# Sharing the last expert-value step between the tensor and vector engines, with reordered start-up loads, an earlier first layer norm and finer output stores

A Trainium2 kernel in raw Bass, reviewed for correctness before it was run.

## The reference

~~~python
import math
import jax, jax.numpy as jnp
from jax import lax
import numpy as np
D_MODEL = 2048
BATCH = 1
SEQ = 256
DEPTH = 1
CHUNK = 64
N_META = 16
SSD_D_INNER = 2048
SSD_HEADDIM = 64
SSD_HEADS = SSD_D_INNER // SSD_HEADDIM
SSD_GROUPS = 8
SSD_STATE = 128
SSD_CONV = 4
SSD_XBC = SSD_D_INNER + 2 * SSD_GROUPS * SSD_STATE
CF_WIDTH = 2048
CF_CONV = 31
PEER_HEADS = 8
PEER_NKEYS = 128
PEER_EXPERTS = PEER_NKEYS * PEER_NKEYS
PEER_DKEY = 256
PEER_TOPK = 16
PEER_BLOCK = 128
OFF_Z = SSD_D_INNER
OFF_XBC = OFF_Z + SSD_XBC
OFF_DT = OFF_XBC + SSD_HEADS
OFF_CF = OFF_DT + 2 * CF_WIDTH
IN_COLS = OFF_CF + 2 * D_MODEL
LN_EPS = 1e-5
DN_ALPHA = (2.0 * DEPTH) ** 0.25
DN_BETA = (8.0 * DEPTH) ** -0.25
kernel_name = "hybrid_ssd_conformer_peer_block"
def layer_norm(x, g, b):
    xf = x.astype(jnp.float32)
    mu = jnp.mean(xf, -1, keepdims=True)
    var = jnp.mean(jnp.square(xf - mu), -1, keepdims=True)
    return ((xf - mu) * lax.rsqrt(var + LN_EPS) * g.astype(jnp.float32) + b.astype(jnp.float32)).astype(x.dtype)
def causal_dwconv(x, w, b):
    k = w.shape[0]
    xp = jnp.pad(x, ((0, 0), (k - 1, 0), (0, 0)))
    y = lax.conv_general_dilated(xp, w.astype(x.dtype)[:, None, :], window_strides=(1,), padding='VALID',
                                 dimension_numbers=('NWC', 'WIO', 'NWC'), feature_group_count=x.shape[-1])
    return y + b.astype(x.dtype)
def gated_rmsnorm(y, z, w):
    yf = (y.astype(jnp.float32) * jax.nn.silu(z.astype(jnp.float32)))
    shp = yf.shape
    yg = yf.reshape(shp[:-1] + (SSD_GROUPS, shp[-1] // SSD_GROUPS))
    yg = yg * lax.rsqrt(jnp.mean(yg * yg, -1, keepdims=True) + LN_EPS)
    return (yg.reshape(shp) * w.astype(jnp.float32)).astype(z.dtype)
def ssd_chunked(xh, dt, a, bm, cm):
    bsz, L, H, P = xh.shape
    G, N = bm.shape[-2], bm.shape[-1]
    R = H // G
    nc = L // CHUNK
    x = (xh * dt[..., None]).reshape(bsz, nc, CHUNK, G, R, P)
    da = (dt * a).reshape(bsz, nc, CHUNK, G, R)
    bm = bm.reshape(bsz, nc, CHUNK, G, N)
    cm = cm.reshape(bsz, nc, CHUNK, G, N)
    cs = jnp.cumsum(da, axis=2)
    mask = jnp.tril(jnp.ones((CHUNK, CHUNK), dtype=bool))[:, :, None, None]
    seg = cs[:, :, :, None] - cs[:, :, None, :]
    decay = jnp.exp(jnp.where(mask, seg, -jnp.inf))
    scores = jnp.einsum('bcign,bcjgn->bcijg', cm, bm)
    y_diag = jnp.einsum('bcijgr,bcjgrp->bcigrp', scores[..., None] * decay, x)
    xd = x * jnp.exp(cs[:, :, -1:] - cs)[..., None]
    states = jnp.einsum('bcjgn,bcjgrp->bcgrpn', bm, xd)
    chunk_decay = jnp.exp(cs[:, :, -1])
    def step(h, inp):
        s, d = inp
        return h * d[..., None, None] + s, h
    h0 = jnp.zeros((bsz, G, R, P, N), dtype=states.dtype)
    _, prev = lax.scan(step, h0, (jnp.swapaxes(states, 0, 1), jnp.swapaxes(chunk_decay, 0, 1)))
    prev = jnp.swapaxes(prev, 0, 1)
    y_off = jnp.einsum('bcign,bcgrpn->bcigrp', cm, prev) * jnp.exp(cs)[..., None]
    return (y_diag + y_off).reshape(bsz, L, H, P)
def mixer(u, w_in, ssd_conv_w, ssd_conv_b, ssd_dt_bias, ssd_a_log, ssd_d, ssd_norm_w, ssd_out,
          cf_dw_w, cf_dw_b, cf_ln_g, cf_ln_b, cf_out, w_o):
    bsz, L, _ = u.shape
    proj = u @ w_in
    z, xbc, dt_raw, cf_in, gate_raw = jnp.split(proj, [OFF_Z, OFF_XBC, OFF_DT, OFF_CF], axis=-1)
    xbc = jax.nn.silu(causal_dwconv(xbc, ssd_conv_w, ssd_conv_b)).astype(jnp.float32)
    xs, bm, cm = jnp.split(xbc, [SSD_D_INNER, SSD_D_INNER + SSD_GROUPS * SSD_STATE], axis=-1)
    xs = xs.reshape(bsz, L, SSD_HEADS, SSD_HEADDIM)
    bm = bm.reshape(bsz, L, SSD_GROUPS, SSD_STATE)
    cm = cm.reshape(bsz, L, SSD_GROUPS, SSD_STATE)
    dt = jax.nn.softplus(dt_raw.astype(jnp.float32) + ssd_dt_bias.astype(jnp.float32))
    a = -jnp.exp(ssd_a_log.astype(jnp.float32))
    pad = (-L) % CHUNK
    padl = lambda t: jnp.pad(t, ((0, 0), (pad, 0)) + ((0, 0),) * (t.ndim - 2))
    y = ssd_chunked(padl(xs), padl(dt), a, padl(bm), padl(cm))[:, pad:]
    y = y + ssd_d.astype(jnp.float32)[:, None] * xs
    y = gated_rmsnorm(y.reshape(bsz, L, SSD_D_INNER), z, ssd_norm_w)
    y_ssd = y @ ssd_out
    c_val, c_gate = jnp.split(cf_in, 2, axis=-1)
    c = c_val * jax.nn.sigmoid(c_gate)
    c = causal_dwconv(c, cf_dw_w, cf_dw_b)
    c = jax.nn.silu(layer_norm(c, cf_ln_g, cf_ln_b))
    y_cf = c @ cf_out
    g_ssd, g_cf = jnp.split(jax.nn.sigmoid(gate_raw), 2, axis=-1)
    return (g_ssd * y_ssd + g_cf * y_cf) @ w_o
def peer(xf, peer_wq, peer_keys, peer_u, peer_v):
    T = xf.shape[0]
    q = (xf @ peer_wq).reshape(T, PEER_HEADS, 2, PEER_DKEY // 2)
    s = jnp.einsum('thsk,shnk->thsn', q, peer_keys).astype(jnp.float32)
    top_s, top_i = lax.top_k(s, PEER_TOPK)
    cand_s = top_s[:, :, 0, :, None] + top_s[:, :, 1, None, :]
    cand_i = top_i[:, :, 0, :, None] * PEER_NKEYS + top_i[:, :, 1, None, :]
    best_s, best_j = lax.top_k(cand_s.reshape(T, PEER_HEADS, PEER_TOPK * PEER_TOPK), PEER_TOPK)
    idx = jnp.take_along_axis(cand_i.reshape(T, PEER_HEADS, PEER_TOPK * PEER_TOPK), best_j, axis=-1)
    gate = jax.nn.softmax(best_s, axis=-1)
    tp = (-T) % PEER_BLOCK
    nb = (T + tp) // PEER_BLOCK
    xb = jnp.pad(xf, ((0, tp), (0, 0))).reshape(nb, PEER_BLOCK, D_MODEL)
    ib = jnp.pad(idx, ((0, tp), (0, 0), (0, 0))).reshape(nb, PEER_BLOCK, PEER_HEADS, PEER_TOPK)
    gb = jnp.pad(gate, ((0, tp), (0, 0), (0, 0))).reshape(nb, PEER_BLOCK, PEER_HEADS, PEER_TOPK)
    def block(args):
        xt, it, gt = args
        ue = peer_u[it]
        act = jax.nn.gelu(jnp.einsum('td,thkd->thk', xt, ue).astype(jnp.float32), approximate=False) * gt
        ve = peer_v[it]
        return jnp.einsum('thk,thkd->td', act.astype(ve.dtype), ve)
    out = lax.map(block, (xb, ib, gb)).reshape(nb * PEER_BLOCK, D_MODEL)
    return out[:T].astype(xf.dtype)
def setup_inputs(seed: int = 0) -> dict:
    key = jax.random.key(seed)
    ks = jax.random.split(key, 26)
    f32 = jnp.float32
    nrm = lambda k, shp, sc: jax.random.normal(k, shp, f32) * sc
    dt0 = jnp.exp(jax.random.uniform(ks[6], (DEPTH, SSD_HEADS), f32) * (math.log(0.1) - math.log(0.001)) + math.log(0.001))
    return {
        "x": nrm(ks[0], (BATCH, SEQ, D_MODEL), 1.0),
        "meta": nrm(ks[1], (N_META, D_MODEL), 1.0),
        "ln0_g": 1.0 + nrm(ks[2], (D_MODEL,), 0.02),
        "ln0_b": nrm(ks[3], (D_MODEL,), 0.02),
        "w_in": nrm(ks[4], (DEPTH, D_MODEL, IN_COLS), D_MODEL ** -0.5),
        "ssd_conv_w": nrm(ks[5], (DEPTH, SSD_CONV, SSD_XBC), SSD_CONV ** -0.5),
        "ssd_conv_b": nrm(ks[7], (DEPTH, SSD_XBC), 0.01),
        "ssd_dt_bias": dt0 + jnp.log(-jnp.expm1(-dt0)),
        "ssd_a_log": jnp.log(jax.random.uniform(ks[8], (DEPTH, SSD_HEADS), f32, 1.0, 16.0)),
        "ssd_d": 1.0 + nrm(ks[9], (DEPTH, SSD_HEADS), 0.1),
        "ssd_norm_w": 1.0 + nrm(ks[10], (DEPTH, SSD_D_INNER), 0.02),
        "ssd_out": nrm(ks[11], (DEPTH, SSD_D_INNER, D_MODEL), SSD_D_INNER ** -0.5),
        "cf_dw_w": nrm(ks[12], (DEPTH, CF_CONV, CF_WIDTH), CF_CONV ** -0.5),
        "cf_dw_b": nrm(ks[13], (DEPTH, CF_WIDTH), 0.01),
        "cf_ln_g": 1.0 + nrm(ks[14], (DEPTH, CF_WIDTH), 0.02),
        "cf_ln_b": nrm(ks[15], (DEPTH, CF_WIDTH), 0.02),
        "cf_out": nrm(ks[16], (DEPTH, CF_WIDTH, D_MODEL), CF_WIDTH ** -0.5),
        "w_o": nrm(ks[17], (DEPTH, D_MODEL, D_MODEL), DN_BETA * D_MODEL ** -0.5),
        "ln1_g": 1.0 + nrm(ks[18], (DEPTH, D_MODEL), 0.02),
        "ln1_b": nrm(ks[19], (DEPTH, D_MODEL), 0.02),
        "peer_wq": nrm(ks[20], (DEPTH, D_MODEL, PEER_HEADS * PEER_DKEY), D_MODEL ** -0.5),
        "peer_keys": nrm(ks[21], (DEPTH, 2, PEER_HEADS, PEER_NKEYS, PEER_DKEY // 2), (PEER_DKEY // 2) ** -0.5),
        "peer_u": nrm(ks[22], (DEPTH, PEER_EXPERTS, D_MODEL), D_MODEL ** -0.5),
        "peer_v": nrm(ks[23], (DEPTH, PEER_EXPERTS, D_MODEL), DN_BETA),
        "ln2_g": 1.0 + nrm(ks[24], (DEPTH, D_MODEL), 0.02),
        "ln2_b": nrm(ks[25], (DEPTH, D_MODEL), 0.02),
    }
def reference(x, meta, ln0_g, ln0_b, w_in, ssd_conv_w, ssd_conv_b, ssd_dt_bias, ssd_a_log, ssd_d,
              ssd_norm_w, ssd_out, cf_dw_w, cf_dw_b, cf_ln_g, cf_ln_b, cf_out, w_o, ln1_g, ln1_b,
              peer_wq, peer_keys, peer_u, peer_v, ln2_g, ln2_b):
    bsz = x.shape[0]
    h = jnp.concatenate([jnp.broadcast_to(meta[None].astype(x.dtype), (bsz, N_META, D_MODEL)), x], axis=1)
    h = layer_norm(h, ln0_g, ln0_b)
    for l in range(DEPTH):
        m = mixer(h, w_in[l], ssd_conv_w[l], ssd_conv_b[l], ssd_dt_bias[l], ssd_a_log[l], ssd_d[l],
                  ssd_norm_w[l], ssd_out[l], cf_dw_w[l], cf_dw_b[l], cf_ln_g[l], cf_ln_b[l], cf_out[l], w_o[l])
        h = layer_norm(DN_ALPHA * h + m, ln1_g[l], ln1_b[l])
        f = peer(h.reshape(-1, D_MODEL), peer_wq[l], peer_keys[l], peer_u[l], peer_v[l]).reshape(h.shape)
        h = layer_norm(DN_ALPHA * h + f, ln2_g[l], ln2_b[l])
    return h[:, N_META:]
_drawn_inputs = setup_inputs
def setup_inputs(seed=0):
    import zlib
    import numpy as np
    out = dict(_drawn_inputs(seed))
    spreads = {}
    factors = {'ssd_conv_b': 3.233,
     'ssd_norm_w': 2.884,
     'cf_dw_b': 3.59,
     'cf_ln_g': 3.374,
     'cf_ln_b': 3.373,
     'ln2_g': 2.84,
     'ln2_b': 2.73}
    for name, (base, spread) in spreads.items():
        noise = np.random.default_rng([zlib.crc32(name.encode()), seed]).standard_normal(out[name].shape)
        drawn = base * np.exp(spread * noise) if base else spread * noise
        out[name] = __import__('jax').numpy.asarray(drawn.astype(out[name].dtype))
    for name, factor in factors.items():
        out[name] = (out[name] * factor).astype(out[name].dtype)
    return out
~~~

## The kernel before

This version passed the check below.

Parts that the change does not touch are left out, as marked.

~~~python
from contextlib import ExitStack
import concourse.bass as bass
from concourse import mybir
from concourse.alu_op_type import AluOpType as ALU
ACT = mybir.ActivationFunctionType
AX = mybir.AxisListType
F32 = mybir.dt.float32
U32 = mybir.dt.uint32
F32R = mybir.dt.float32r
P = 128
D = 2048
SEQ, META = 256, 16
L = META + SEQ
KT = D // P
SW = 256
NS = D // SW
GROUPS, HEADS, HPG, HD = 8, 32, 4, 64
KC, KF = 4, 31
XBC = D + 2 * GROUPS * P
OFF_XBC = D
OFF_DT = OFF_XBC + XBC
OFF_VAL = OFF_DT + HEADS
OFF_CGATE = OFF_VAL + D
OFF_GSSD = OFF_CGATE + D
OFF_GCF = OFF_GSSD + D
CHUNKS = [(0, META), (META, META + P), (META + P, L)]
PH, NK, TOPK = 8, 128, 16
NT = SEQ // P
EPS = 1e-5
ALPHA = 2.0 ** 0.25
LOW = -3.0e38
UNITS = 4
KU = KT // UNITS
S_GROUP = 1
S_SSD = S_GROUP + 5 * GROUPS
S_CF = S_SSD + 2 * NS
S_WO = S_CF + 2 * NS
S_WQ = S_WO + NS
S_END = S_WQ + NS
TOPK_STEPS = 17
UB = 4
LN_X, LN_META, LN_H1, LN_OUT = (0, 2), 1, 3, 5
def build(nc, A, out):
# ... lines 44 to 47 left out
    with ExitStack() as ctx:
        def sb(name, shape, dt=F32):
            return ctx.enter_context(nc.sbuf_tensor(name, shape, dt))
# ... lines 51 to 54 left out
        def sem(name):
            return ctx.enter_context(nc.semaphore(name))
# ... lines 57 to 114 left out
        mix1 = rflat.rearrange("p (a b) -> p a b", a=KT)
        gflat = gain[:, :, :].rearrange("p a b -> p (a b)")
        cT = gflat.rearrange("p (a b) -> p a b", a=KT)
        csq = mem_a[:, 0:KT * SEQ].rearrange("p (a b) -> p a b", a=KT)
# ... lines 119 to 122 left out
        cand2 = mem_a[:, 1024:1536].rearrange("p (t a) -> p t a", t=2)
        hot = mem_a[:, 1536:2048].rearrange("p (t k i) -> p t k i", t=2, k=TOPK)
        topv = mem_a[:, 2048:2112].rearrange("p (a b) -> p a b", a=4)
        topif = mem_a[:, 2112:2176].rearrange("p (a b) -> p a b", a=4)
# ... lines 127 to 131 left out
        pick = mem_a[:, 2432:2496].rearrange("p (s a b) -> p s a b", s=2, a=2)
        scs = [mem_a[:, 2560 + 512 * i:3072 + 512 * i].rearrange("p (a b) -> p a b", a=4) for i in range(2)]
        keysT = mem_a[:, 3584:5632].rearrange("p (a b) -> p a b", a=2 * PH)
        keyrow = mem_a[:, 5632:7680].rearrange("p (a b) -> p a b", a=2 * PH)
        gates = route[:, 0:256].rearrange("p (a b) -> p a b", b=TOPK)
        idx = route[:, 256:544].rearrange("p (a b) -> p a b", b=TOPK).bitcast(U32)
        dots, gel, wgt, ixu, ixv = (route[:, 544 + 32 * i:576 + 32 * i].rearrange("p (a b) -> p a b", a=2)
                                    for i in range(5))
        ixu, ixv = ixu.bitcast(U32), ixv.bitcast(U32)
        gsum, grec = route[:, 704:706], route[:, 706:708]
        ubuf = [gflat[:, 0:D], gflat[:, D:2 * D], mem_a[:, 5632:5632 + D], spare[:, :]]
        vbuf = [mem_b[:, D * i:D * (i + 1)] for i in range(UB)]
        diag = [rinv[:, i // 2, i % 2 * P:(i % 2 + 1) * P] for i in range(4)]
        ps = ctx.enter_context(nc.psum_tensor("ps", [P, 8, 512], F32))
        T0, T1, T2, T3 = (ps[:, 4 + i, :] for i in range(4))
        x_loaded = [sem(f"x_loaded{i}") for i in range(NT)]
        meta_loaded, gain_loaded, param_loaded, keys_loaded = (sem(n) for n in (
            "meta_loaded", "gain_loaded", "param_loaded", "keys_loaded"))
        raw_loaded = [sem(f"raw_loaded{i}") for i in range(UNITS)]
        c_cols_loaded = [sem(f"c_cols_loaded{i}") for i in range(UNITS)]
        hi_ready, lo_ready, unit_done = sem("hi_ready"), sem("lo_ready"), sem("unit_done")
        u_loaded = [sem(f"u_loaded{i}") for i in range(UB)]
        v_loaded = [sem(f"v_loaded{i}") for i in range(UB)]
        const_step, const_ready = sem("const_step"), sem("const_ready")
        vec_step, gated = sem("vec_step"), sem("gated")
        var_ready, sd_done, ln_done = sem("var_ready"), sem("sd_done"), sem("ln_done")
        turned, turned_hi, turned_lo = sem("turned"), sem("turned_hi"), sem("turned_lo")
        rel_ready, w_ready, tabs_ready = sem("rel_ready"), sem("w_ready"), sem("tabs_ready")
        x1_ready, ex_ready, alog_ready, ecl_ready = (sem(n) for n in ("x1_ready", "ex_ready", "alog_ready", "ecl_ready"))
        tabs_done, tabs_copied, proj_copied = sem("tabs_done"), sem("tabs_copied"), sem("proj_copied")
        r_ready, csb_done, seg_ready, ecs_ready, exp_ready = (sem(n) for n in (
            "r_ready", "csb_done", "seg_ready", "ecs_ready", "exp_ready"))
        conv_ready, xg_ready, xpose_done, score_done = (sem(n) for n in (
            "conv_ready", "xg_ready", "xpose_done", "score_done"))
        xtm_ready, btm_ready, mt_ready, state_done, s_ready = (sem(n) for n in (
            "xtm_ready", "btm_ready", "mt_ready", "state_done", "s_ready"))
        y_done, v_ready, sq_ready, nsum_done, nsd_ready, ynorm_ready = (sem(n) for n in (
            "y_done", "v_ready", "sq_ready", "nsum_done", "nsd_ready", "ynorm_ready"))
        glu_ready = sem("glu_ready")
        sg_ready, mix_ready = sem("sg_ready"), sem("mix_ready")
        cf_ready, mean_done, cen_ready, csq_ready, cvar_done, csd_ready, cn_ready, silu_ready, c_ready = (sem(n) for n in (
            "cf_ready", "mean_done", "cen_ready", "csq_ready", "cvar_done", "csd_ready", "cn_ready", "silu_ready",
            "c_ready"))
        m_ready = sem("m_ready")
        res_ready, res_turned, res_copied = sem("res_ready"), sem("res_turned"), sem("res_copied")
        q_copied, sc_done, sc_copied, topk_done = (sem(n) for n in ("q_copied", "sc_done", "sc_copied", "topk_done"))
        gexp_in, topk_step, weight_step = sem("gexp_in"), sem("topk_step"), sem("weight_step")
        ix_staged, u_used, v_used, gelu_ready, wgt_ready, diag_ready = (sem(n) for n in (
            "ix_staged", "u_used", "v_used", "gelu_ready", "wgt_ready", "diag_ready"))
        stored, waited = sem("stored"), sem("waited")
        block = ctx.enter_context(nc.Block())
        TURN_X = 3
        TURN_META = TURN_X + 4
        TURN_KEYS = TURN_X + 4 * NT + 1
        TURN_H1 = TURN_KEYS + 4
        TURN_END = TURN_H1 + 4 * NT
        WITH_LO = [*range(TURN_X, TURN_KEYS), *range(TURN_H1, TURN_END)]
        def turn_x(t, q):
            return TURN_X + 5 * t + q
        def turn_h1(t, q):
            return TURN_H1 + 2 * q + t
        def bank(i):
            return ps[:, 4 + i % 4, :]
        def slab_done(eng, s):
            eng.wait_ge(unit_done, s * UNITS + UNITS)
        def run_steps(eng, step):
            step(0, 0, 0, None, True, True)
            step(1, 1, 0, 0, True, True)
            with eng.Fori(1, PH // 2 - 1) as i:
                step(i * 2, 0, 0, 0, True, True)
                step(i * 2 + 1, 1, 0, 0, True, True)
            step(PH - 2, 0, 0, 0, False, True)
            step(PH - 1, 1, 0, 0, False, False)
            step(PH, 0, 1, 0, False, False)
            step(PH + 1, 1, 1, 1, False, False)
            with eng.Fori(PH // 2 + 1, PH) as i:
                step(i * 2, 0, 1, 1, False, False)
                step(i * 2 + 1, 1, 1, 1, False, False)
            step(2 * PH, 0, None, 1, False, False)
        def settle(eng):
            eng.sem_inc(waited, 1)
        @block.sync
        def _(sp):
            def load_x(t):
                sp.dma_start(rows[:, t, :], x[t * P:(t + 1) * P, :]).then_inc(x_loaded[t], 16)
            def load_gain(g, b, gain_=gain):
                for i, r in enumerate((g, b)):
                    sp.dma_start(gain_[:, i, :], r.partition_broadcast(P)).then_inc(gain_loaded, 16)
            load_x(0)
            sp.dma_start(meta_t, meta).then_inc(meta_loaded, 16)
            load_gain(A["ln0_g"], A["ln0_b"])
            load_x(1)
            at = 0
            for r, n in (("ssd_conv_b", 32), ("ssd_norm_w", 16), ("cf_dw_b", 16), ("cf_ln_g", 16), ("cf_ln_b", 16)):
                sp.dma_start(prow[at:at + n, :], A[r][0].rearrange("(t p) -> t p", p=P)).then_inc(param_loaded, 16)
                at += n
            for k in range(KC):
                sp.dma_start(convrow[32 * k:32 * k + 32, :],
                             A["ssd_conv_w"][0, k].rearrange("(t p) -> t p", p=P)).then_inc(param_loaded, 16)
            sp.dma_start(cfrow, A["cf_dw_w"][0].rearrange("k (t p) -> (k t) p", p=P).rearrange(
                "(a r) p -> r a p", r=124)).then_inc(param_loaded, 16)
            sp.dma_start(head[:, 0:1], A["ssd_dt_bias"][0].rearrange("(h o) -> h o", o=1)).then_inc(param_loaded, 16)
            sp.dma_start(head[:, 1:2], A["ssd_a_log"][0].rearrange("(h o) -> h o", o=1)).then_inc(param_loaded, 16)
            d2 = A["ssd_d"][0].rearrange("(t u) -> u t", u=2)
            with nc.allow_non_contiguous_dma(reason="32 values"):
                for u in range(2):
                    sp.dma_start(dcol[HD * u:HD * u + HD, :],
                                 d2[u:u + 1, :].to_broadcast([HD, KT])).then_inc(param_loaded, 16)
            def unit_rows(w, q, at, n):
                return w[q * KU * P:(q + 1) * KU * P, ds(at, n)].rearrange("(k p) n -> p k n", p=P)
            def load(s, w, at):
                for q in range(UNITS):
                    if not (isinstance(s, int) and s == 0):
                        sp.wait_ge(lo_ready, s * UNITS + (q + 1 - UNITS))
                        settle(sp)
                    sp.dma_start(raw[q][:, :, :], unit_rows(w, q, at, SW)).then_inc(raw_loaded[q], 16)
            def load_bc(s, g):
                for q in range(UNITS):
                    sp.wait_ge(lo_ready, s * UNITS + (q + 1 - UNITS))
                    settle(sp)
                    sp.dma_start(raw[q][:, :, 0:P], unit_rows(w_in, q, g * P + OFF_XBC + D, P)).then_inc(
                        raw_loaded[q], 16)
                    sp.dma_start(raw[q][:, :, P:SW], unit_rows(w_in, q, g * P + OFF_XBC + D + GROUPS * P, P)).then_inc(
                        c_cols_loaded[q], 16)
            load(0, w_in, OFF_DT)
            with sp.Fori(0, GROUPS) as g:
                load(g * 5 + S_GROUP, w_in, g * SW + OFF_XBC)
                load_bc(g * 5 + (S_GROUP + 1), g)
                load(g * 5 + (S_GROUP + 2), w_in, g * SW + OFF_VAL)
                load(g * 5 + (S_GROUP + 3), w_in, g * SW)
                load(g * 5 + (S_GROUP + 4), w_in, g * SW + OFF_CGATE)
            with sp.Fori(0, NS) as i:
                load(i * 2 + S_SSD, w_in, i * SW + OFF_GSSD)
                load(i * 2 + (S_SSD + 1), ssd_out, i * SW)
            with sp.Fori(0, NS) as i:
                load(i * 2 + S_CF, w_in, i * SW + OFF_GCF)
                load(i * 2 + (S_CF + 1), cf_out, i * SW)
            for i in range(2):
                load(i + S_WO, w_o, i * SW)
            slab_done(sp, S_WO - 1)
            sp.dma_start(keyrow, A["peer_keys"][0].rearrange("s h n k -> n (s h) k")).then_inc(keys_loaded, 16)
            load(2 + S_WO, w_o, 2 * SW)
            sp.wait_ge(c_ready, 4)
            load_gain(A["ln1_g"][0], A["ln1_b"][0])
            with sp.Fori(3, NS) as i:
                load(i + S_WO, w_o, i * SW)
            with sp.Fori(0, NS) as i:
                load(i + S_WQ, wq, i * SW)
            sp.wait_ge(lo_ready, S_END * UNITS)
            load_gain(A["ln2_g"][0], A["ln2_b"][0], gain2)
            for t in range(NT):
                for half in range(2):
                    sp.wait_ge(ln_done, 4 * (LN_OUT + t) + 2 * half + 2)
                    c = slice(half * D // 2, (half + 1) * D // 2)
                    sp.dma_start(out[0, t * P:(t + 1) * P, c], rows[:, t, c]).then_inc(stored, 16)
            sp.wait_ge(stored, 2 * 16 * NT)
        @block.gpsimd
        def _(pool):
            pool.memset(ident[:, :], 0.0).then_inc(const_step, 1)
            pool.memset(causal[:, :], 1.0).then_inc(const_step, 1)
            pool.memset(alpha[:, :], 0.0).then_inc(const_step, 1)
            pool.memset(ones[:, :], 1.0).then_inc(const_ready, 1)
            pool.memset(avg[:, :], 1.0 / D).then_inc(const_ready, 1)
            pool.memset(eps[:, :], EPS).then_inc(const_ready, 1)
            pool.iota(iota16[:, :], [[1, TOPK]], base=0, channel_multiplier=0,
                      allow_small_or_imprecise_dtypes=True).then_inc(const_ready, 1)
            pool.wait_ge(const_step, 3)
            pool.affine_select(out=alpha[:, :], in_=alpha[:, :], compare_op=ALU.not_equal, fill=ALPHA, base=0,
                               pattern=[[-1, P]], channel_multiplier=1).then_inc(const_ready, 1)
            pool.affine_select(out=ident[:, :], in_=ident[:, :], compare_op=ALU.not_equal, fill=1.0, base=0,
                               pattern=[[-1, P]], channel_multiplier=1).then_inc(const_ready, 1)
            pool.affine_select(out=causal[:, :], in_=causal[:, :], compare_op=ALU.is_ge, fill=0.0, base=0,
# ... lines 304 to 309 left out
            with pool.Fori(0, S_WQ + 2) as s:
                low_parts(s)
            def gather(dst, table, index, landed):
                pool.indirect_dma_start(dst, None, table, bass.IndirectOffsetOnAxis(ap=index, axis=0)).then_inc(landed, 16)
            def step(s, par, tile_u, tile_v, scores, finds):
                pool.wait_ge(ix_staged, s + 1)
                for k in range(TOPK):
                    b = k % UB
                    if scores and 4 <= k < 4 + UNITS:
                        low_parts(s + (S_WQ + 2), (k - 4,))
                    if tile_u is not None:
                        if not (isinstance(s, int) and s * TOPK + k < UB):
                            pool.wait_ge(u_used, s * TOPK + (k - UB + 1))
                            settle(pool)
                        gather(ubuf[b], peer_u, ixu[:, par, k:k + 1], u_loaded[b])
                    if tile_v is not None:
                        if not (isinstance(s, int) and (s - 1) * TOPK + k < UB):
                            pool.wait_ge(v_used, s * TOPK + (k - UB + 1 - TOPK))
                            settle(pool)
                        gather(vbuf[b], peer_v, ixv[:, 1 - par, k:k + 1], v_loaded[b])
            run_steps(pool, step)
        @block.tensor
        def _(pe):
            def turn(i, sources, waits=()):
                for s, n in waits:
                    pe.wait_ge(s, n)
                if i >= 4:
                    pe.wait_ge(turned_hi, i - 3)
                    if i - 4 in WITH_LO:
                        pe.wait_ge(turned_lo, WITH_LO.index(i - 4) + 1)
                at = 0
                for src in sources:
# ... lines 342 to 383 left out
            pe.matmul(T1[:, 6 * HEADS:7 * HEADS], hsm[7][:, 0:P], ident[0:HEADS, 0:HEADS],
                      start=True, stop=True).then_inc(tabs_done, 1)
            def group(g, first=False):
                if not first:
                    pe.wait_ge(proj_copied, g * 5 + 3)
# ... lines 389 to 396 left out
                pe.matmul(T1, ones[0:HEADS, :], rmask[:, 1, :, :].rearrange("p a b -> p (a b)"),
                          start=True, stop=True).then_inc(csb_done, 1)
                pe.wait_ge(proj_copied, g * 5 + 6)
                product(g * 5 + (S_GROUP + 2), 0, h_all)
# ... lines 401 to 422 left out
                pe.matmul(T3[:, HPG * HD:2 * HPG * HD], btm[:, 0, :], xw[:, 0, :],
                          start=True, stop=True).then_inc(state_done, 1)
                for q in range(2, UNITS):
                    unit(g * 5 + (S_GROUP + 3), q, 2, h_seq)
# ... lines 427 to 471 left out
            m_act = split(ym_split, 0, SEQ)
            pe.nop().then_inc(res_turned, 2)
            pe.wait_ge(sg_ready, 2 * NS + 1)
            def turn_res(n, j):
# ... lines 476 to 509 left out
            h1_act = split(h_split, 0, SEQ)
            pe.nop().then_inc(sc_done, 2)
            def turn_quarter(q):
                for t in range(NT):
                    turn(turn_h1(t, q), [rows[:, t, (4 * q + r) * P:(4 * q + r + 1) * P] for r in range(4)],
                         [(ln_done, 4 * LN_H1 + 2 * q + t + 1)])
            turn_quarter(0)
            pe.wait_ge(q_copied, 1)
            for q in range(UNITS):
                if q + 1 < UNITS:
                    turn_quarter(q + 1)
                pe.wait_ge(turned_hi, turn_h1(NT - 1, q) + 1)
                pe.wait_ge(turned_lo, WITH_LO.index(turn_h1(NT - 1, q)) + 1)
                unit(S_WQ, q, 0, h1_act)
            head_scores(0, 0)
            pe.wait_ge(q_copied, 2)
            product(S_WQ + 1, 0, h1_act)
            head_scores(1, 1)
            def v_bank(t, c):
                return ps[:, 4 * (1 - t) + c, :]
            def residual(t):
                for c in range(4):
                    pe.matmul(v_bank(t, c), alpha[:, :], rows[:, t, c * 512:(c + 1) * 512],
                              start=True, stop=False, skip_group_check=True)
            residual(0)
            def step(s, par, tile_u, tile_v, scores, finds):
                if isinstance(s, int) and s == PH + 1:
                    pe.wait_ge(sc_copied, 2 + PH)
                    residual(1)
                for k in range(TOPK):
                    if tile_v is not None:
                        b = k % UB
                        pe.wait_ge(v_loaded[b], (s - 1) * (TOPK // UB * 16) + (k // UB + 1) * 16)
                        pe.wait_ge(diag_ready, (s - 1) * TOPK + (k + 1))
                        for c in range(4):
                            last = pe.matmul(v_bank(tile_v, c), diag[b], vbuf[b][:, c * 512:(c + 1) * 512],
                                             start=False, stop=False, skip_group_check=True)
                        last.then_inc(v_used, 1)
                    if scores and 3 <= k < 3 + UNITS:
                        if k == 3:
                            pe.wait_ge(q_copied, s + 3)
                        unit(s + (S_WQ + 2), k - 3, 0, h1_act)
                    if scores and k == 3 + UNITS:
                        head_scores(s + 2, par)
            run_steps(pe, step)
        @block.scalar
        def _(act):
            act.nop().then_inc(proj_copied, 5)
            act.nop().then_inc(sg_ready, 1)
            act.nop().then_inc(res_copied, 2)
            act.nop().then_inc(q_copied, 1)
            act.nop().then_inc(sc_copied, 2)
            def high_parts(s, units=range(UNITS), bc=None):
                for q in units:
                    act.wait_ge(raw_loaded[q], s * 16 + 16)
                    if bc is not None:
                        act.wait_ge(c_cols_loaded[q], bc * 16 + 16)
                    if not (isinstance(s, int) and s == 0):
                        act.wait_ge(unit_done, s * UNITS + (q + 1 - UNITS))
                    act.activation(whi[q][:, :, :], raw[q][:, :, :], ACT.Copy).then_inc(hi_ready, 1)
            def sqrt_table():
                act.activation(unused[:, :], eps[:, :], ACT.Sqrt)
            def ln_sd(n, p=P, mv=mv, sd=sd):
                act.wait_ge(var_ready, n + 1)
                act.activation(sd[0:p, 0:1], mv[0:p, 1:2], ACT.Sqrt, bias=eps[0:p, :]).then_inc(sd_done, 1)
            def turned_copy(i, dst, src):
                act.wait_ge(turned, i + 1)
                act.activation(dst, src, ACT.Copy).then_inc(turned_hi, 1)
            act.wait_ge(const_ready, 7)
            ln_sd(LN_X[0])
            turned_copy(0, pcol[:, :], bank(0)[:, 0:96])
            turned_copy(1, convw[:, :, :].rearrange("p a b -> p (a b)"), bank(1)[:, 0:128])
            turned_copy(2, cfw[:, :], bank(2)[:, 0:496])
            for t in range(NT):
                for q in range(4):
                    i = turn_x(t, q)
                    turned_copy(i, h_split[:, 0, 4 * q:4 * q + 4, META + t * P:META + (t + 1) * P],
                                bank(i).rearrange("p (a b) -> p a b", a=4))
                if t == 0:
                    ln_sd(LN_META, META)
                    ln_sd(LN_X[1], mv=hmv[1], sd=hsd[1])
                    high_parts(0)
                    turned_copy(TURN_META, h_split[:, 0, :, 0:META],
                                bank(TURN_META)[:, 0:KT * META].rearrange("p (a b) -> p a b", a=KT))
            act.wait_ge(param_loaded, 16 * 14)
# ... lines 595 to 606 left out
            act.activation(edec[:, :], T1[:, 6 * HEADS:7 * HEADS], ACT.Copy).then_inc(tabs_copied, 1)
            def group(g, first=False):
                s = g * 5 + S_GROUP
                high_parts(s + 1, (3,) if first else range(UNITS), bc=g)
# ... lines 611 to 715 left out
            sc_copy(1, 1)
            def step(s, par, tile_u, tile_v, scores, finds):
                if scores:
                    high_parts(s + (S_WQ + 2))
# ... lines 720 to 723 left out
                if tile_v == 0:
                    act.wait_ge(gexp_in, s)
                    for t in range(NT):
                        e = gates[:, ds(s + (t * PH - 1), 1), :].rearrange("p a b -> p (a b)")
                        act.activation(e, e, ACT.Exp)
                act.wait_ge(u_used, s * TOPK)
                act.activation(gel[:, 1 - par, :], dots[:, 1 - par, :], ACT.Gelu).then_inc(gelu_ready, 1)
                act.wait_ge(wgt_ready, s)
                for k in range(TOPK):
                    if not (isinstance(s, int) and (s - 1) * TOPK + k < 4):
                        act.wait_ge(v_used, s * TOPK + (k - 3 - TOPK))
                    act.activation(diag[k % 4], ident[:, :], ACT.Copy, scale=wgt[:, 1 - par, k:k + 1]).then_inc(
                        diag_ready, 1)
                    if scores and k == 7:
# ... lines 738 to 746 left out
        def _(dve):
            dve.nop().then_inc(conv_ready, 4)
            dve.nop().then_inc(cf_ready, 1)
            dve.nop().then_inc(glu_ready, 1)
            dve.nop().then_inc(mix_ready, 1)
            dve.nop().then_inc(res_ready, 2)
            dve.nop().then_inc(topk_done, 2)
            count = [0]
            def done(ins):
# ... lines 756 to 761 left out
            def ln_stats(src, p=P, stats=stats, quarters=range(4)):
                for q in quarters:
                    last = dve.bn_stats(stats[0:p, q, :], quarter(src, q))
                done(last)
            def aggregate(mv=mv, stats=stats, p=P):
                then()
                dve.bn_aggr(mv[0:p, :], stats[0:p, :, :].rearrange("p a b -> p (a b)")).then_inc(var_ready, 1)
            def layer_norm(n, rows_, gain=gain, src=None, gain_load=None):
                aggregate()
                if gain_load:
                    dve.wait_ge(gain_loaded, gain_load)
                normalise(n, rows_, gain=gain, src=src)
            def normalise(n, rows_, p=P, gain=gain, src=None, mv=mv, sd=sd):
                dve.wait_ge(var_ready, n + 1)
                dve.wait_ge(sd_done, n + 1)
                done(dve.reciprocal(sd[0:p, 1:2], sd[0:p, 0:1]))
                then()
                for half in range(2):
                    parts = (2 * half, 2 * half + 1)
                    for q in parts:
                        c = slice(q * 512, (q + 1) * 512)
                        done(dve.scalar_tensor_tensor(rows_[:, c], quarter(rows_ if src is None else src, q),
                                                      mv[0:p, 0:1], gain[0:p, 0, c], ALU.subtract, ALU.mult))
                    for i, q in enumerate(parts):
                        c = slice(q * 512, (q + 1) * 512)
                        dve.wait_ge(vec_step, count[0] - 1 + i)
                        dve.scalar_tensor_tensor(rows_[:, c], rows_[:, c], sd[0:p, 1:2], gain[0:p, 1, c],
                                                 ALU.mult, ALU.add).then_inc(ln_done, 1)
            def turned_low(i, q, a, b):
                dve.wait_ge(turned_hi, i + 1)
                dve.tensor_tensor(h_split[:, 1, 4 * q:4 * q + 4, a:b], bank(i).rearrange("p (a b) -> p a b", a=4),
                                  f32(h_split[:, 0, 4 * q:4 * q + 4, a:b]), ALU.subtract).then_inc(turned_lo, 1)
            dve.wait_ge(x_loaded[0], 16)
            ln_stats(rows[:, 0, :])
            dve.wait_ge(meta_loaded, 16)
            ln_stats(meta_t, META, stats=hstats[0])
            layer_norm(LN_X[0], rows[:, 0, :], gain_load=32)
            dve.wait_ge(x_loaded[1], 16)
            ln_stats(rows[:, 1, :], stats=hstats[1])
            aggregate(mv, hstats[0], META)
            aggregate(hmv[1], hstats[1])
            for q in range(2):
                turned_low(turn_x(0, q), q, META, META + P)
            normalise(LN_META, meta_t, META)
            for q in range(2, 4):
                turned_low(turn_x(0, q), q, META, META + P)
            normalise(LN_X[1], rows[:, 1, :], mv=hmv[1], sd=hsd[1])
            dve.wait_ge(turned_hi, TURN_META + 1)
            dve.tensor_tensor(h_split[:, 1, :, 0:META], bank(TURN_META)[:, 0:KT * META].rearrange(
                "p (a b) -> p a b", a=KT), f32(h_split[:, 0, :, 0:META]), ALU.subtract).then_inc(turned_lo, 1)
            for q in range(4):
                turned_low(turn_x(1, q), q, META + P, L)
# ... lines 814 to 816 left out
            slab_done(dve, 0)
            done(dve.tensor_scalar(xb, ps[0:HEADS, 0, 0:L], head[:, 0:1], None, ALU.add))
            then()
            dve.scalar_tensor_tensor(xa, xb, -1.0, xb, ALU.mult, ALU.max).then_inc(x1_ready, 1)
            dve.wait_ge(ex_ready, 1)
            done(dve.tensor_scalar(s_, u_, 2.0, None, ALU.add))
            then()
            done(dve.reciprocal(q_, s_))
# ... lines 825 to 856 left out
            PER = 4 * (KC - 1) + 1 + 2 + 2 + 3 + 2 * (KF - 1) + 1
# ... lines 858 to 876 left out
            def taps(g, first, end):
                for back in range(first, end):
                    k = KF - 1 - back
                    t0 = max(META, back)
                    for u in range(2):
# ... lines 882 to 894 left out
                        else:
                            ins.then_inc(cf_ready, 1)
            def short_conv(g, half):
                tiles = (g * 2, g * 2 + 1, g + 16, g + 24)
                for k in range(KC - 1, -1, -1):
                    for i in (2 * half, 2 * half + 1):
                        w = convw[:, k, ds(tiles[i], 1)]
                        m = KC - 1 - k
                        if k == KC - 1:
                            if i % 2 == 0:
                                dve.wait_ge(proj_copied, g * 5 + (6 + half))
                            done(dve.tensor_scalar(acc[:, i, :], xin[:, i, :], w, None, ALU.mult))
                        else:
# ... lines 908 to 912 left out
                            else:
                                ins.then_inc(conv_ready, 1)
            def group(g, first=False):
                def last_taps(a, b):
                    if not first:
# ... lines 918 to 967 left out
                hold()
                dve.tensor_tensor(state[:, 1, :], state[:, 1, :], T3[:, HPG * HD:2 * HPG * HD], ALU.add).then_inc(
                    s_ready, 1)
                dve.wait_ge(y_done, g + 1)
# ... lines 972 to 1035 left out
            for n in range(NS):
# ... lines 1037 to 1043 left out
                dve.scalar_tensor_tensor(r[:, :, :], f32(h_split[:, 1, tiles, META:L]), ALPHA,
                                         r[:, :, :], ALU.mult, ALU.add).then_inc(res_ready, 1)
                if n % 2 and n > 1:
                    chunk_stats(n // 2 - 1)
            chunk_stats(NS // 2 - 1)
            dve.wait_ge(gain_loaded, 64)
            then()
            for t in range(NT):
# ... lines 1052 to 1060 left out
            for q in range(4):
# ... lines 1062 to 1065 left out
                for t in range(NT):
                    dve.wait_ge(vec_step, count[0] - 1 + t)
                    dve.scalar_tensor_tensor(rows[:, t, c], rows[:, t, c], hsd[t][:, 1:2], gain[:, 1, c],
                                             ALU.mult, ALU.add).then_inc(ln_done, 1)
                if q:
                    low_quarter(q - 1)
# ... lines 1072 to 1167 left out
            find_experts(0, 0, [1])
            def weights(s, par):
                dve.wait_ge(gelu_ready, s)
                e = gates[:, ds(s - 1, 1), :].rearrange("p a b -> p (a b)")
                dve.tensor_reduce(gsum[:, par:par + 1], e, AX.X, ALU.add).then_inc(weight_step, 1)
                dve.wait_ge(weight_step, s * 2 - 1)
                dve.reciprocal(grec[:, par:par + 1], gsum[:, par:par + 1]).then_inc(weight_step, 1)
                dve.wait_ge(weight_step, s * 2)
                if not (isinstance(s, int) and s < 3):
                    dve.wait_ge(diag_ready, s * TOPK - 2 * TOPK)
                dve.scalar_tensor_tensor(wgt[:, 1 - par, :], gel[:, 1 - par, :], grec[:, par:par + 1], e,
                                         ALU.mult, ALU.mult).then_inc(wgt_ready, 1)
            def finish(t):
                dve.wait_ge(v_used, (t + 1) * PH * TOPK)
                sums = ps[:, 4 * (1 - t):4 * (1 - t) + 4, :]
                ln_stats(sums)
                layer_norm(LN_OUT + t, rows[:, t, :], gain=gain2, src=sums, gain_load=96)
            def step(s, par, tile_u, tile_v, scores, finds):
                for k in range(TOPK):
                    if k == 1 and tile_v is not None:
                        weights(s, par)
                    if k == 4 and tile_v is None:
                        find_experts(1, 1, [0])
                    if k == 2 and isinstance(s, int) and s == 1:
                        find_experts(1, 1, [1])
                    if k == 6 and finds and tile_v is not None:
                        find_experts(s + 1, 1 - par)
                    if k == 5 and isinstance(s, int) and s == PH + 1:
                        finish(0)
                    if k == 9 and tile_u is not None:
                        if finds and tile_v is not None:
                            dve.wait_ge(topk_done, s + 4)
                        if not (isinstance(s, int) and s < 2):
                            dve.wait_ge(v_used, s * TOPK - TOPK)
                        settle(dve)
                        dve.tensor_copy(ixu[:, 1 - par, :], idx[:, ds(s + 1, 1), :].rearrange("p a b -> p (a b)"))
                        dve.tensor_copy(ixv[:, par, :], idx[:, ds(s, 1), :].rearrange("p a b -> p (a b)")).then_inc(
                            ix_staged, 1)
                    if tile_u is not None:
                        b = k % UB
                        dve.wait_ge(u_loaded[b], s * (TOPK // UB * 16) + (k // UB + 1) * 16)
                        dve.tensor_tensor_reduce(ubuf[b], ubuf[b], rows[:, tile_u, :], 1.0, 0.0,
                                                 ALU.mult, ALU.add, dots[:, par, k:k + 1]).then_inc(u_used, 1)
            run_steps(dve, step)
            finish(1)
_INS = ["x", "meta", "ln0_g", "ln0_b", "w_in", "ssd_conv_w", "ssd_conv_b", "ssd_dt_bias", "ssd_a_log", "ssd_d",
        "ssd_norm_w", "ssd_out", "cf_dw_w", "cf_dw_b", "cf_ln_g", "cf_ln_b", "cf_out", "w_o", "ln1_g", "ln1_b",
        "peer_wq", "peer_keys", "peer_u", "peer_v", "ln2_g", "ln2_b"]
def kernel(**inputs):
    import numpy as _np
    import concourse.bacc as _bacc
    from concourse import mybir as _mybir
    from concourse.bass_utils import run_bass_kernel_spmd as _run
    nc = _bacc.Bacc("TRN2", target_bir_lowering=False, num_devices=1)
    arrays, A = {}, {}
    for name in _INS:
        a = _np.ascontiguousarray(inputs[name])
        arrays[f"in_{name}"] = a
        A[name] = nc.dram_tensor(f"in_{name}", a.shape, _mybir.dt.from_np(a.dtype), kind="ExternalInput").ap()
    out = nc.dram_tensor("out", (1, SEQ, D), _mybir.dt.float32, kind="ExternalOutput").ap()
# ... lines 1228 to 1230 left out
~~~

## The change

In the final PEER step the vector engine has no more dot products to do, so it takes three of the sixteen gathered value rows (3, 6 and 9). It sums them, weighted, into a free gather buffer, and the tensor engine adds that sum with one identity matmul per bank. At start-up the first statistics are aggregated as soon as the first x tile lands, the square-root table is loaded early, and loads not needed at once are issued later. The output is stored in quarters, so that stores overlap the last normalisation.

~~~diff
--- before.py
+++ after.py
@@ -143,8 +143,9 @@
         vbuf = [mem_b[:, D * i:D * (i + 1)] for i in range(UB)]
         diag = [rinv[:, i // 2, i % 2 * P:(i % 2 + 1) * P] for i in range(4)]
         ps = ctx.enter_context(nc.psum_tensor("ps", [P, 8, 512], F32))
         T0, T1, T2, T3 = (ps[:, 4 + i, :] for i in range(4))
+        dve_rows, share = (3, 6, 9), ubuf[0]
         x_loaded = [sem(f"x_loaded{i}") for i in range(NT)]
         meta_loaded, gain_loaded, param_loaded, keys_loaded = (sem(n) for n in (
             "meta_loaded", "gain_loaded", "param_loaded", "keys_loaded"))
         raw_loaded = [sem(f"raw_loaded{i}") for i in range(UNITS)]
@@ -177,8 +178,9 @@
         q_copied, sc_done, sc_copied, topk_done = (sem(n) for n in ("q_copied", "sc_done", "sc_copied", "topk_done"))
         gexp_in, topk_step, weight_step = sem("gexp_in"), sem("topk_step"), sem("weight_step")
         ix_staged, u_used, v_used, gelu_ready, wgt_ready, diag_ready = (sem(n) for n in (
             "ix_staged", "u_used", "v_used", "gelu_ready", "wgt_ready", "diag_ready"))
+        share_step = sem("share_step")
         stored, waited = sem("stored"), sem("waited")
         block = ctx.enter_context(nc.Block())
         TURN_X = 3
         TURN_META = TURN_X + 4
@@ -218,10 +220,9 @@
                 for i, r in enumerate((g, b)):
                     sp.dma_start(gain_[:, i, :], r.partition_broadcast(P)).then_inc(gain_loaded, 16)
             load_x(0)
             sp.dma_start(meta_t, meta).then_inc(meta_loaded, 16)
-            load_gain(A["ln0_g"], A["ln0_b"])
-            load_x(1)
+            sp.dma_start(gain[:, 0, :], A["ln0_g"].partition_broadcast(P)).then_inc(gain_loaded, 16)
             at = 0
             for r, n in (("ssd_conv_b", 32), ("ssd_norm_w", 16), ("cf_dw_b", 16), ("cf_ln_g", 16), ("cf_ln_b", 16)):
                 sp.dma_start(prow[at:at + n, :], A[r][0].rearrange("(t p) -> t p", p=P)).then_inc(param_loaded, 16)
                 at += n
@@ -236,8 +237,10 @@
             with nc.allow_non_contiguous_dma(reason="32 values"):
                 for u in range(2):
                     sp.dma_start(dcol[HD * u:HD * u + HD, :],
                                  d2[u:u + 1, :].to_broadcast([HD, KT])).then_inc(param_loaded, 16)
+            sp.dma_start(gain[:, 1, :], A["ln0_b"].partition_broadcast(P)).then_inc(gain_loaded, 16)
+            load_x(1)
             def unit_rows(w, q, at, n):
                 return w[q * KU * P:(q + 1) * KU * P, ds(at, n)].rearrange("(k p) n -> p k n", p=P)
             def load(s, w, at):
                 for q in range(UNITS):
@@ -279,13 +282,13 @@
                 load(i + S_WQ, wq, i * SW)
             sp.wait_ge(lo_ready, S_END * UNITS)
             load_gain(A["ln2_g"][0], A["ln2_b"][0], gain2)
             for t in range(NT):
-                for half in range(2):
-                    sp.wait_ge(ln_done, 4 * (LN_OUT + t) + 2 * half + 2)
-                    c = slice(half * D // 2, (half + 1) * D // 2)
+                for q in range(4):
+                    sp.wait_ge(ln_done, 4 * (LN_OUT + t) + q + 1)
+                    c = slice(q * 512, (q + 1) * 512)
                     sp.dma_start(out[0, t * P:(t + 1) * P, c], rows[:, t, c]).then_inc(stored, 16)
-            sp.wait_ge(stored, 2 * 16 * NT)
+            sp.wait_ge(stored, 4 * 16 * NT)
         @block.gpsimd
         def _(pool):
             pool.memset(ident[:, :], 0.0).then_inc(const_step, 1)
             pool.memset(causal[:, :], 1.0).then_inc(const_step, 1)
@@ -540,8 +543,16 @@
                     if tile_v is not None:
                         b = k % UB
                         pe.wait_ge(v_loaded[b], (s - 1) * (TOPK // UB * 16) + (k // UB + 1) * 16)
                         pe.wait_ge(diag_ready, (s - 1) * TOPK + (k + 1))
+                        if tile_u is None and k in dve_rows:
+                            pe.wait_ge(share_step, dve_rows.index(k) + 1)
+                            pe.nop().then_inc(v_used, 1)
+                            continue
+                        if tile_u is None and k == dve_rows[-1] + 2:
+                            for c in range(4):
+                                pe.matmul(v_bank(tile_v, c), ident[:, :], share[:, c * 512:(c + 1) * 512],
+                                          start=False, stop=False, skip_group_check=True)
                         for c in range(4):
                             last = pe.matmul(v_bank(tile_v, c), diag[b], vbuf[b][:, c * 512:(c + 1) * 512],
                                              start=False, stop=False, skip_group_check=True)
                         last.then_inc(v_used, 1)
@@ -575,8 +586,9 @@
             def turned_copy(i, dst, src):
                 act.wait_ge(turned, i + 1)
                 act.activation(dst, src, ACT.Copy).then_inc(turned_hi, 1)
             act.wait_ge(const_ready, 7)
+            sqrt_table()
             ln_sd(LN_X[0])
             turned_copy(0, pcol[:, :], bank(0)[:, 0:96])
             turned_copy(1, convw[:, :, :].rearrange("p a b -> p (a b)"), bank(1)[:, 0:128])
             turned_copy(2, cfw[:, :], bank(2)[:, 0:496])
@@ -792,11 +804,13 @@
                 dve.tensor_tensor(h_split[:, 1, 4 * q:4 * q + 4, a:b], bank(i).rearrange("p (a b) -> p a b", a=4),
                                   f32(h_split[:, 0, 4 * q:4 * q + 4, a:b]), ALU.subtract).then_inc(turned_lo, 1)
             dve.wait_ge(x_loaded[0], 16)
             ln_stats(rows[:, 0, :])
+            aggregate()
             dve.wait_ge(meta_loaded, 16)
             ln_stats(meta_t, META, stats=hstats[0])
-            layer_norm(LN_X[0], rows[:, 0, :], gain_load=32)
+            dve.wait_ge(gain_loaded, 32)
+            normalise(LN_X[0], rows[:, 0, :])
             dve.wait_ge(x_loaded[1], 16)
             ln_stats(rows[:, 1, :], stats=hstats[1])
             aggregate(mv, hstats[0], META)
             aggregate(hmv[1], hstats[1])
@@ -1202,8 +1216,19 @@
                         settle(dve)
                         dve.tensor_copy(ixu[:, 1 - par, :], idx[:, ds(s + 1, 1), :].rearrange("p a b -> p (a b)"))
                         dve.tensor_copy(ixv[:, par, :], idx[:, ds(s, 1), :].rearrange("p a b -> p (a b)")).then_inc(
                             ix_staged, 1)
+                    if tile_u is None and k in dve_rows:
+                        b, i = k % UB, dve_rows.index(k)
+                        dve.wait_ge(v_loaded[b], (s - 1) * (TOPK // UB * 16) + (k // UB + 1) * 16)
+                        w = wgt[:, 1 - par, k:k + 1]
+                        if i == 0:
+                            dve.wait_ge(wgt_ready, s)
+                            dve.tensor_scalar(share, vbuf[b], w, None, ALU.mult).then_inc(share_step, 1)
+                        else:
+                            dve.wait_ge(share_step, i)
+                            dve.scalar_tensor_tensor(share, vbuf[b], w, share, ALU.mult, ALU.add).then_inc(
+                                share_step, 1)
                     if tile_u is not None:
                         b = k % UB
                         dve.wait_ge(u_loaded[b], s * (TOPK // UB * 16) + (k // UB + 1) * 16)
                         dve.tensor_tensor_reduce(ubuf[b], ubuf[b], rows[:, tile_u, :], 1.0, 0.0,
~~~

## The check

The check is the build for the chip, then a run in the instruction-level simulator with its race detector on. The run must end, and the outputs must be finite and agree with the reference within bounds. The ways it can end:

A. it passes
B. a data race: two accesses to the same memory (SBUF, PSUM or DRAM) that nothing orders, a PSUM bank conflict among them
C. a semaphore race: a wait that different increments can meet, or an increment or clear that is not ordered with a wait and can change what the wait sees
D. deadlock or hang: instructions wait on each other for ever, whether the build finds the cycle, the simulator stops, or the run times out
E. NaN or inf turns up in an output or on the way
F. wrong values: finite, but they differ from the reference by more than the check allows
G. a read of memory that was never written or still holds another tile's data, or an access out of bounds
H. the build refuses the kernel: no space, an operand or instruction that the hardware rules do not allow, or a check of the builder such as low-precision accumulation
I. the chip stops the program with an error

## The review, before the run

**Ring credit `v_used` in step 16 (highest risk).** `v_used` frees both `vbuf[b]` and `diag[k % 4]`. Until now every increment came from `last.then_inc(v_used, 1)`, a matmul completion. The change adds `pe.nop().then_inc(v_used, 1)` for rows 3, 6 and 9.

The Trainium skill's PSUM page says a nop runs on the sequencer. It waits only for earlier matmuls to be dispatched, and its increment is no completion signal for them.

- `v_used` is 240 when step 15 has finished. The intended order is row 0 → 241, row 1 → 242, row 2 → 243, nop for row 3 → 244.
- The nop is held by `pe.wait_ge(share_step, 1)` and by the row 3 waits on `v_loaded[3]` and `diag_ready`. None of these depends on the matmuls of rows 0 to 2.
- Rows 0 to 3 need only `v_used` credits up to 240, so they can all be loaded early. The vector engine makes one pass over row 3, while the tensor engine has twelve fp32 512-column matmuls for rows 0 to 2. `share_step` can therefore be 1 while those are still queued.
- The nop can then supply count 241, 242 or 243. For k=6 the pool waits for 256+(6−4+1−16)=243. Rows 0 and 1 plus the nop meet that while row 2 still reads `vbuf[2]`.
- ACT's wait for `diag[2]` at k=6 is also 243, so the stationary operand is exposed too.

The same pattern recurs at rows 6 and 9. This is a wait that different increments can meet, with overwrites of `vbuf` and `diag` behind it. The older nops on counters precede the engine increments on the same counter, so they do not have this problem.

**`share` = `ubuf[0]`.** Its last earlier user is the step 15, k=12 dot product. `weights(16, 0)` waits for `gelu_ready` 16, which ACT gives only after `u_used` 256, so the buffer is free. There are no u gathers in step 16. The chain `dve.wait_ge(share_step, i)` orders the in-place sums. The tensor engine reads at k=11, after `share_step` 3 at k=9. Safe.

**Vector reads of `vbuf`.** The waits are 976, 992 and 1008 on `v_loaded[3]`, `[2]` and `[1]`, which match 15×64 plus 16, 32 and 48. Row 3's overwrite at k=7 waits for 244, and the intended 244th count follows `share_step`. The weights come from `wgt[:, 1, :]` after `wgt_ready` 16.

**Cycles.** Row 6's gather needs `v_used` 243 and row 9's needs 246. Neither needs a later `share_step`, so no deadlock. The final count is 13 matmul increments plus 3 nops = 16, so `finish(1)` still reaches 256. The final increment is row 15's matmul.

**Numerics.** Identity times `share` adds the three weighted rows to the open PSUM sums with `start=False`, in the right banks 0–3. Only fp32 rounding order changes. The branch runs only where `tile_u is None`, which is step 16.

**Start-up.** `gain_loaded` still reaches 32 from two DMAs before `normalise`. `param_loaded` still totals 14×16. `x_loaded[1]` is separate. The early `aggregate()` waits through `then()` for the `stats` writes, and meta uses `hstats[0]`. The later `aggregate(mv, ...)` waits for the reads of `mv`. Safe.

**`sqrt_table()`.** `eps` is written before `const_ready` 7. The output goes to `unused`, whose declaration is not shown. Low risk.

**Stores.** The prior `ln_done` total is 20. Quarter q of tile t waits for 20+4t+q+1, matching the order in `normalise`. Eight DMAs give `stored` 128 = `4 * 16 * NT`. Safe.

**Build.** One more semaphore and operand forms already in use; no objection expected.

The place that deserves least trust is `pe.nop().then_inc(v_used, 1)`. The open question is whether the detector separates sequencer increments from matmul completions. If it orders everything on one engine by program order, the version passes.

A 0.34, B 0.18, C 0.38, D 0.03, E 0.01, F 0.03, G 0.01, H 0.02, I 0.00

Forecast: C

## The result

The version failed with a semaphore race.

~~~text
SemaphoreRace: PE (I-7595) increments semaphore 190:v_used from 243 to 244 and is not ordered after Activation (I-9230)'s wait for it >= 241, which can be met by PE (I-7579) (incremented it to 241) and also by this update: on hardware the wait may pass after either.
~~~

## The repair

A later version passed the same check. Against the failing version:

~~~diff
--- before.py
+++ after.py
@@ -539,29 +539,30 @@
                 if isinstance(s, int) and s == PH + 1:
                     pe.wait_ge(sc_copied, 2 + PH)
                     residual(1)
                 for k in range(TOPK):
                     if tile_v is not None:
                         b = k % UB
                         pe.wait_ge(v_loaded[b], (s - 1) * (TOPK // UB * 16) + (k // UB + 1) * 16)
                         pe.wait_ge(diag_ready, (s - 1) * TOPK + (k + 1))
                         if tile_u is None and k in dve_rows:
-                            pe.wait_ge(share_step, dve_rows.index(k) + 1)
-                            pe.nop().then_inc(v_used, 1)
                             continue
                         if tile_u is None and k == dve_rows[-1] + 2:
                             for c in range(4):
                                 pe.matmul(v_bank(tile_v, c), ident[:, :], share[:, c * 512:(c + 1) * 512],
                                           start=False, stop=False, skip_group_check=True)
+                        behind = tile_u is None and k - 1 in dve_rows
+                        if behind:
+                            pe.wait_ge(share_step, dve_rows.index(k - 1) + 1)
                         for c in range(4):
                             last = pe.matmul(v_bank(tile_v, c), diag[b], vbuf[b][:, c * 512:(c + 1) * 512],
                                              start=False, stop=False, skip_group_check=True)
-                        last.then_inc(v_used, 1)
+                        last.then_inc(v_used, 2 if behind else 1)
                     if scores and 3 <= k < 3 + UNITS:
                         if k == 3:
                             pe.wait_ge(q_copied, s + 3)
                         unit(s + (S_WQ + 2), k - 3, 0, h1_act)
                     if scores and k == 3 + UNITS:
                         head_scores(s + 2, par)
             run_steps(pe, step)
         @block.scalar
         def _(act):
~~~

## Which parts matter

Each of these was run through the same check:

- only the part of the repair at lines 548 to 549 (from `pe.wait_ge(share_step, dve_rows.index(k) + 1)`) of the failing version: failed with a data race ("RaceCondition: Single-core race (core 0) / WRITE(mem_b) without proper synchronization with prior op READ(mem_b) which is DVE instruction #2061, but this WRITE is only synchronized with DVE instructions through #2060. The current op is SDMA packets on SWDGE queue 0 (qPoolDynamic) engines 0,1,2,3,4,5,6,7,8,9,10,11,12,13,14,15 (#503 on engine 0). / Prior Instruction I-12268 : DVE TensorScalarPtr wait:S[wgt_ready]>=16 out=[dt.float32@gain_set:[[4096, 128], [1, 2048]]] in=[dt.float32@mem_b_set+6144:[[8192, 128], [1, 2048]], dt.float32@route_set+627:[[720, 12")
- only the part of the repair at lines 555 to 555 (from `for c in range(4):`) of the failing version: failed with a semaphore race, as before
- the repair without its part at lines 548 to 549 (from `pe.wait_ge(share_step, dve_rows.index(k) + 1)`) of the failing version: failed with a semaphore race, as before
- the repair without its part at lines 558 to 558 (from `last.then_inc(v_used, 1)`) of the failing version: deadlocked ("DeadlockException: Deadlock detected! / simulate(): machine quiescent with 11 timeline(s) still parked — deadlock: /   core 0 I-12279: parked on SemWait { wait: SyncWait { sync_type: semaphore, id: 190, ant_name: Some("v_used"), wait_mode: sem_ge_imm, wait_value: Some(256), wait_reg: None }, receive_overhead_ns: 7 }")

## Why

**Fault.** In step 16 (`tile_u is None`) the change gives rows 3, 6 and 9 a credit by `pe.nop().then_inc(v_used, 1)`. Every other `v_used` credit comes from `last.then_inc(v_used, 1)`, the completion of a matmul. The counter frees `diag[k % 4]` for ACT and `vbuf[b]` for the gathers.

**Arithmetic.** `v_used` stands at 240 after step 15.

- Rows 0, 1 and 2 should bring 241, 242 and 243, and the nop of row 3 brings 244. The reported step "from 243 to 244" is therefore that nop, and the increment to 241 is row 0's last matmul.
- The numbers agree if each wait, matmul and nop takes one number. Rows 1 and 2 take two waits and four matmuls each, and row 3 takes three waits and the nop: 7579 + 6 + 6 + 4 = 7595.
- ACT's wait is `s * TOPK + (k - 3 - TOPK)`. With s = 16 it is 241 at k = 4, just before `diag[0]` is overwritten.

**Why nothing orders them.** The nop waits for `v_loaded[3]`, for `diag_ready` 244 and for `share_step` 1. ACT gives `diag_ready` 244 at k = 3, before its wait for 241. The vector engine gives `share_step` from row 3 alone. None of these needs row 0's matmul to be complete, nor ACT to be past its wait. By the Trainium skill's PSUM page, a nop's increment can fire while earlier matmuls are still in flight. The nop can then be the increment that makes 241.

**The repair.** It deletes the wait and the nop (548–549). The matmuls of the next row, k = 4, 7 or 10, wait for `share_step` and add 2 on completion. Every step-16 credit is then a matmul completion.

- The new counts are 243 after row 2, 245 after row 4, 248 after row 7, 251 after row 10 and 256 after row 15.
- `vbuf[3]` is refilled at k = 7 on `v_used` 244, which is first met by row 4's jump to 245. That jump follows `share_step` 1, so the vector engine's read is covered.
- At k = 10 the wait is 247, met by 248 after `share_step` 2. At k = 13 it is 250, met by 251 after `share_step` 3.

This cures the fault; it does not merely quiet the report.

**What the runs decide.**

- The repair without 548–549 keeps the nops and fails as before, and so does the added wait (555) alone. No run that kept the nops as they are passed.
- Removing 548–549 alone gives a data race. Row 4's matmul now makes 244 with no link to `share_step`, and the gather writes `mem_b` over the vector engine's read at offset 6144, which is `vbuf[3]`.
- Without the increment of 2 (558), step 16 gives 13 credits, so the count stops at 253. The vector engine's `finish(1)`, after `run_steps`, waits for 256. No instruction holds back the missing three credits; none exists.

No run shows the repair without the wait at 555. That it is needed follows from the data race and the counts above. The start-up loads, `sqrt_table()`, the early `aggregate()` and the quarter stores are unchanged by the repair, and the repaired version passed with them.

**Not settled.** Only row 3's nop is reported; that rows 6 and 9 have the same fault is read from the code. No run puts a different kind of tensor-engine instruction in the nop's place.

## On a chip

Yes, it could do harm: by the Trainium skill's PSUM page a trailing nop's increment is no completion signal, so ACT could overwrite `diag[0]`, or a gather `vbuf[0]`, while row 0's matmuls still read them, giving wrong sums. Whether the timing on a chip ever lets the nop get that far ahead is not shown.

## The review in hindsight

The forecast was right. The step that decided it was to list what holds the nop and note that "None of these depends on the matmuls of rows 0 to 2", and then to see that it "can then supply count 241, 242 or 243".

The worked example used the waits at k = 6 for 243. The first exposed waits are at k = 4, where ACT and the pool both wait for 241, and the tool named ACT's. Working the first trip after the ring wraps would have matched the report exactly.

The review left open whether the detector treats a sequencer increment differently from a matmul completion, and so kept 0.34 on a pass. The result answers that for this kernel: the increment to 244 was not taken as ordered behind the one to 241.

## What to carry to other kernels

When one row of a ring is handed to another engine, check which instruction now gives its credit. An increment on a nop among matmul increments on the same counter is not a completion signal and can meet an earlier wait unless something else orders it. Check that the credit comes with a completion, that it follows the other engine's read, and that the total is kept; the repair here put the credit on the next matmul and made that matmul wait for the read. Dropping the credit deadlocked, and dropping the nop together with its wait gave a data race.
